# A change to a kernel

A Trainium2 kernel in raw Bass. Each change is traced through the code before it is run; then its result is given, and at the end why.

## The inputs

From the reference program:

~~~python
D_MODEL = 1024
BATCH = 1
SEQ = 256
DEPTH = 2
DEC_BATCH = 8
DEC_SEQ = 8
PAST_LEN = 2048
PAGE_SIZE = 128
N_EVEN = (DEPTH + 1) // 2
N_ODD = DEPTH // 2
N_MLA_HEADS = 8
Q_LORA = 256
KV_LORA = 256
D_NOPE = 64
D_ROPE = 32
D_V = 64
ROPE_BASE = 10000.0
MLA_SCALE = (D_NOPE + D_ROPE) ** -0.5
SWA_GROUPS = ((128, 1), (512, 4), (2048, 16))
N_SWA_GROUPS = 3
SWA_HEADS_PER_GROUP = 4
N_SWA_HEADS = N_SWA_GROUPS * SWA_HEADS_PER_GROUP
SWA_HEAD_DIM = 128
SWA_SCALE = SWA_HEAD_DIM ** -0.5
N_BUCKETS = 32
MAX_DISTANCE = 2048
IN_ATTN = Q_LORA + KV_LORA + D_ROPE + 3 * N_SWA_HEADS * SWA_HEAD_DIM
OUT_ATTN = N_MLA_HEADS * D_V + SWA_HEADS_PER_GROUP * SWA_HEAD_DIM
D_CONV = D_MODEL
CONV_WIDTH = 3
N_MEM = 256
N_MEM_HEADS = 4
MEM_HEAD_DIM = D_MODEL // N_MEM_HEADS
MEM_SCALE = MEM_HEAD_DIM ** -0.5
N_KEYS = 128
N_EXPERTS = N_KEYS * N_KEYS
N_PEER_HEADS = 8
D_KEY = 256
D_KEY_HALF = D_KEY // 2
TOPK = 16
PEER_BLOCK = 128
Q_BLOCK = 128
LN_EPS = 1e-5
~~~

The reference program's inputs, by name, type and shape:

~~~text
x_prompt: float32 [1, 256, 1024]
x_sample: float32 [8, 8, 1024]
cache_mla: float32 [1, 160, 128, 288]
page_table: int32 [8, 16]
cache_swa_w128: float32 [1, 8, 128, 2, 4, 128]
cache_swa_w512: float32 [1, 8, 512, 2, 4, 128]
cache_swa_w2048: float32 [1, 8, 2048, 2, 4, 128]
state_conv: float32 [1, 8, 2, 1024]
cache_mem_kv: float32 [2, 8, 256, 2, 4, 256]
mem_prompt: float32 [1, 256, 1024]
attn_w_in: float32 [1, 1024, 5152]
mla_q_norm: float32 [1, 256]
mla_kv_norm: float32 [1, 256]
mla_w_uq: float32 [1, 256, 768]
mla_w_uk: float32 [1, 256, 8, 64]
mla_w_uv: float32 [1, 256, 8, 64]
attn_w_out: float32 [1, 1024, 1024]
rel_bias: float32 [32, 12]
conv_w_in: float32 [1, 1024, 3072]
conv_w: float32 [1, 3, 1024]
conv_w_out: float32 [1, 1024, 1024]
mem_wq: float32 [2, 1024, 1024]
mem_wk: float32 [2, 1024, 1024]
mem_wv: float32 [2, 1024, 1024]
mem_wo: float32 [2, 1024, 1024]
ln_mix_g: float32 [2, 1024]
ln_mix_b: float32 [2, 1024]
ln_mem_g: float32 [2, 1024]
ln_mem_b: float32 [2, 1024]
ln_ffn_g: float32 [2, 1024]
ln_ffn_b: float32 [2, 1024]
peer_wq: float32 [2, 1024, 2048]
peer_subkeys: float32 [2, 8, 2, 128, 128]
peer_u: float32 [2, 16384, 1024]
peer_v: float32 [2, 16384, 1024]
~~~

## The kernel

This version passes the check below. Parts that the changes do not touch are left out, as marked.

~~~python
import math
import numpy as np
import concourse.bass as bass
from concourse import mybir
from contextlib import ExitStack, contextmanager
F32 = mybir.dt.float32
I32 = mybir.dt.int32
U32 = mybir.dt.uint32
ALU = mybir.AluOpType
ACT = mybir.ActivationFunctionType
AX = mybir.AxisListType.X
ds = bass.ds
STAGES = []
P = 128
D = 1024
KC = D // P
SEQ = 256
DEC_B, DEC_S = 8, 8
T = SEQ + DEC_B * DEC_S
TILES = [(0, 128), (128, 128), (256, 64)]
# ... lines 21 to 35 left out
SWA_GROUPS = ((128, 1), (512, 4), (2048, 16))
# ... lines 37 to 63 left out
class Chain:
    def __init__(self, eng, sem, start=0):
        self.eng, self.sem, self.n, self.start = eng, sem, 0, start
    def __call__(self, ins):
        self.n += 1
        ins.then_inc(self.sem, 1)
        self.eng.wait_ge(self.sem, self.start + self.n)
class Kernel:
    def __init__(self, nc, ctx, io):
        self.nc, self.ctx, self.io = nc, ctx, io
# ... lines 74 to 80 left out
        self.first_landed = ctx.enter_context(nc.semaphore("first_landed"))
        self.query_landed = ctx.enter_context(nc.semaphore("query_landed"))
        self.table_landed = ctx.enter_context(nc.semaphore("table_landed"))
        self.queries_zeroed, self.n_zeroed = ctx.enter_context(nc.semaphore("queries_zeroed")), 0
        self.wq_landed = [ctx.enter_context(nc.semaphore(f"wq_landed{n}")) for n in range(4)]
        self.pages_ahead = ctx.enter_context(nc.semaphore("pages_ahead"))
        self.w_ahead = [ctx.enter_context(nc.semaphore(f"w_ahead{n}")) for n in range(2)]
        self.n_ahead = 0
# ... lines 89 to 91 left out
        self.copies, self.n_copied = self.plan_copies(), 0
# ... lines 93 to 96 left out
        self.ps = ctx.enter_context(nc.psum_tensor("ps", [P, 8, 512], F32))
        self.ident = self.sb(ctx, "ident", [P, P])
# ... lines 99 to 102 left out
    def sb(self, ctx, name, shape, dt=F32, side="left"):
        return ctx.enter_context(self.nc.sbuf_tensor(name, shape, dt, side=side))
    def plan_copies(self):
        io, pieces, zero_rows = self.io, [], []
        for g, (w, _) in enumerate(SWA_GROUPS):
            src, dst = io[f"cache_swa_w{w}"][0], io[f"swa_sample{g}"][0]
            rows = w - DEC_S
            step = {120: 120, 504: 504, 2040: 510}[rows]
# ... lines 111 to 114 left out
            if w > SEQ:
                ahead = io[f"swa_prompt{g}"][0, 0, 0:w - SEQ].rearrange("(i p) c h d -> p i c (h d)", p=P)
# ... lines 117 to 120 left out
        for _ in range(min(n, len(self.copies) - self.n_copied)):
# ... lines 122 to 124 left out
    def sem(self, name):
        num = self.first_sem + self.bank * self.bank_size + len(self.held)
        assert len(self.held) < self.bank_size
        self.held.append(self.nc.alloc_semaphore(name=name, num=num))
        return self.held[-1]
    @contextmanager
    def block(self):
        STAGES.append(self.held[0].name if self.held else "-")
        if self.blocks >= 2:
            first = self.first_sem + (self.bank + 1) % 3 * self.bank_size
            self.nc.sync.sem_clear(range(first, first + self.bank_size))
        with self.nc.Block() as block:
            yield block
        for handle in self.held:
            self.nc.release_semaphore(handle)
        self.held, self.bank, self.blocks = [], (self.bank + 1) % 3, self.blocks + 1
def start_stage(k):
    nc, io = k.nc, k.io
    with ExitStack() as ctx:
        zeroed = k.sem("st_zeroed")
        loaded, turned, bank_free = k.sem("st_loaded"), k.sem("st_turned"), k.sem("st_free")
        block = ctx.enter_context(k.block())
# ... lines 147 to 150 left out
        def _(sp):
            sp.dma_start(k.ident[:, :], io["ident"]).then_inc(loaded, 16)
            sp.dma_start(k.x[:, 0:2, :], io["x_prompt"][0].rearrange("(i p) d -> p i d", p=P)).then_inc(loaded, 16)
            sp.dma_start(k.x[0:64, 2, :], io["x_sample"].rearrange("b s d -> (b s) d")).then_inc(loaded, 16)
            sp.dma_start(k.first_weights, io["attn_w_in"][0][:, 0:272].rearrange("(c p) n -> p c n", p=P)).then_inc(
                k.first_landed, 16)
        @block.vector
        def _(dve):
            dve.memset(k.zeros[:, :], 0.0).then_inc(zeroed, 1)
        @block.tensor
        def _(pe):
            pe.wait_ge(loaded, 48)
            for n, (src, rows, _, _, half) in enumerate(jobs):
                wait(pe, bank_free, n - 1)
                for j in range(4):
                    c = half * 4 + j
                    last = pe.transpose(k.ps[:, n % 2, j * P:j * P + rows], src[:, c * P:(c + 1) * P],
                                        k.ident[0:rows, 0:rows])
                last.then_inc(turned, 1)
        @block.scalar
        def _(act):
            for n, (_, rows, dst, t0, half) in enumerate(jobs):
                act.wait_ge(turned, n + 1)
                bank = k.ps[:, n % 2, :].rearrange("p (j t) -> p j t", j=4)
                act.activation(dst[:, half * 4:half * 4 + 4, t0:t0 + rows], bank[:, :, 0:rows],
                               ACT.Copy).then_inc(bank_free, 1)
def gemm_stage(k, name, jobs, beside=None, copies=(), slots=2, ahead=None, room=None, first_slot=0):
    nc = k.nc
    with ExitStack() as ctx:
        ring = k.sb(ctx, name + "_w", [P, slots, KC * 512]) if room is None else room
        landed = [k.sem(f"{name}_w_landed{s}") for s in range(slots)]
        chunk_done, bank_free = k.sem(name + "_chunk_done"), k.sem(name + "_bank_free")
        block = ctx.enter_context(k.block())
# ... lines 184 to 216 left out
        def _(pe):
            for kind, aT, w, chunk, out, pairs, base in plan():
                kc = aT.shape[1]
                def product(i):
# ... lines 221 to 242 left out
                    if paired:
                        j, (t0, rows) = len(parts(kind, aT, chunk)) - 1, parts(kind, aT, chunk)[-1]
                        for c in range(kc):
                            for s in range(2):
                                mm = pe.matmul(k.ps[64 * s:64 * s + 64, 4 * s + j, 0:chunk], aT[:, c, t0:t0 + rows],
                                               chunk_view(base + 2 * i + s, kc, chunk)[:, c, :], start=(c == 0), stop=(c == kc - 1))
                                if c == kc - 1:
                                    mm.then_inc(chunk_done, 1)
# ... lines 251 to 254 left out
            def _(pool):
                beside.gpsimd(pool)
        @block.scalar
        def _(act):
            for kind, aT, w, chunk, out, pairs, base in plan():
                def evacuate(i):
                    for s in range(2):
                        n = base + 2 * i + s
                        act.wait_ge(chunk_done, n + 1)
                        ps = parts(kind, aT, chunk)
                        for j, part in enumerate(ps):
# ... lines 266 to 273 left out
                            last = act.activation(dst, src, ACT.Copy)
                        last.then_inc(bank_free, 1)
                for i in range(pairs):
                    evacuate(i)
class Ring:
    def __init__(self, k, ctx, name, slots, tile=None, first_slot=0):
        self.k, self.slots, self.ahead, self.first_slot = k, slots, 0, first_slot
        self.tile = k.sb(ctx, name + "_w", [P, slots, KC * 512]) if tile is None else tile
    def view(self, n, kc, chunk):
        return self.tile[:, (n + self.first_slot) % self.slots, 0:kc * chunk].rearrange("p (c n) -> p c n", c=kc)
    def load(self, sp, n, job, i):
# ... lines 285 to 296 stand in the diff
             for i in range(job[2].shape[1] // job[3] // 2)]
    n_out = 1 if out_job else 0
    n_mid = sum(job[2].shape[1] // job[3] // 2 for job in mid)
    turn_chunk = 2 * n_out + turn_at
    with ExitStack() as ctx:
        gain, shift = k.sb(ctx, name + "_gain", [P, D]), k.sb(ctx, name + "_shift", [P, D])
# ... lines 303 to 305 left out
        NR = ring.slots
        w_landed = [k.sem(f"{name}_w_landed{s}") for s in range(NR)]
        chunk_done, bank_free = k.sem(name + "_chunk_done"), k.sem(name + "_bank_free")
        landed, mem_landed = k.sem(name + "_landed"), k.sem(name + "_mem_landed")
        chain, var_ready = k.sem(name + "_chain"), k.sem(name + "_var")
        root_ready, x_ready = k.sem(name + "_root"), k.sem(name + "_x")
        turned, xT_ready = k.sem(name + "_turned"), k.sem(name + "_xT_ready")
        block = ctx.enter_context(k.block())
        TURN_BANKS = (3, 7)
        def parts(kind, aT, chunk):
            tokens = aT.shape[2]
# ... lines 317 to 322 stand in the diff
        def loads_of_slot(n):
            return sum(1 for m in range(first, n + 1) if m % NR == n % NR)
        @block.sync
        def _(sp):
            def load(n):
                job, i = units[n // 2]
                wait(sp, chunk_done, n - NR + 1)
                ring.load(sp, n, job, i).then_inc(w_landed[n % NR], 16)
                if n < len(copies):
                    k.copy_some(sp, copies[n])
            def load_norm():
                for dst, src in ((gain, gain_src), (shift, shift_src)):
# ... lines 335 to 340 stand in the diff
                load_norm()
            for n in range(first, 2 * len(units)):
# ... lines 343 to 348 stand in the diff
                (kind, aT, w, chunk, _), i = units[u]
                kc = aT.shape[1]
                paired = kind == "tok" and aT.shape[2] % P == 64
# ... lines 352 to 358 stand in the diff
                    wv = view(n, kc, chunk)
                    for j, part in enumerate(parts(kind, aT, chunk)):
# ... lines 361 to 370 left out
                    if not paired:
                        mm.then_inc(chunk_done, 1)
                        between(n + 1)
                if paired:
                    j, (t0, rows) = len(parts(kind, aT, chunk)) - 1, parts(kind, aT, chunk)[-1]
                    for c in range(kc):
                        for s in range(2):
                            mm = pe.matmul(k.ps[64 * s:64 * s + 64, 4 * s + j, 0:chunk], aT[:, c, t0:t0 + rows],
                                           ring.view(2 * u + s, kc, chunk)[:, c, :], start=(c == 0), stop=(c == kc - 1))
                            if c == kc - 1:
                                mm.then_inc(chunk_done, 1)
                    between(2 * u + 2)
            def turn(n):
                if n != turn_chunk:
                    return
                for n2 in range(6):
# ... lines 387 to 390 left out
                    for j in range(4):
                        c = half * 4 + j
                        mm = pe.transpose(k.ps[:, TURN_BANKS[n2 % 2], j * P:j * P + rows],
                                          k.x[0:rows, i, c * P:(c + 1) * P], k.ident[0:rows, 0:rows])
                    mm.then_inc(turned, 1)
            turn(0)
# ... lines 397 to 408 stand in the diff
                (kind, aT, w, chunk, out), i = units[u]
                for s in range(2):
                    n = 2 * u + s
                    act.wait_ge(chunk_done, n + 1)
                    ps = parts(kind, aT, chunk)
                    for j, part in enumerate(ps):
                        if kind == "tok":
                            c0 = (2 * i + s) * chunk
                            dst = out[0:part[1], j, c0:c0 + chunk]
# ... lines 418 to 424 left out
                    last.then_inc(bank_free, 1)
                    between(n + 1)
            def take_turned(n):
                if n != turn_chunk:
                    return
                for n2 in range(6):
                    i, half = divmod(n2, 2)
                    t0, rows = TILES[i]
                    act.wait_ge(turned, n2 + 1)
                    bank = k.ps[:, TURN_BANKS[n2 % 2], :].rearrange("p (j t) -> p j t", j=4)
                    act.activation(k.xT[:, half * 4:half * 4 + 4, t0:t0 + rows], bank[:, :, 0:rows],
                                   ACT.Copy).then_inc(xT_ready, 1)
            def roots(n):
                if n == 2 * n_out:
                    for i, (_, rows) in enumerate(TILES):
                        act.wait_ge(var_ready, i + 1)
                        act.activation(rstd[0:rows, i:i + 1], rstd[0:rows, i:i + 1], ACT.Sqrt).then_inc(root_ready, 1)
                take_turned(n)
# ... lines 443 to 449 stand in the diff
            wait(dve, bank_free, 2 * n_out)
            for i, (_, n) in enumerate(TILES):
                dve.scalar_tensor_tensor(out=k.x[0:n, i, :], in0=k.x[0:n, i, :], scalar=ALPHA, in1=k.h[0:n, i, :],
                                         op0=ALU.mult, op1=ALU.add).then_inc(chain, 1)
# ... lines 454 to 464 left out
            for i, (_, n) in enumerate(TILES):
                dve.wait_ge(chain, 9 + i + 1)
                dve.tensor_scalar(out=rstd[0:n, i:i + 1], in0=mv[0:n, i, 1:2], scalar1=EPS, scalar2=None,
                                  op0=ALU.add).then_inc(var_ready, 1)
# ... lines 469 to 474 left out
            for i, (_, n) in enumerate(TILES):
# ... lines 476 to 478 left out
                dve.tensor_tensor(out=k.x[0:n, i, :], in0=k.x[0:n, i, :], in1=gain[0:n, :],
                                  op=ALU.mult).then_inc(chain, 1)
# ... lines 481 to 486 stand in the diff
    _, aT, w, chunk, _ = out_job
    with ExitStack() as ctx:
        gain, shift = k.sb(ctx, name + "_gain", [P, D]), k.sb(ctx, name + "_shift", [P, D])
# ... lines 490 to 492 left out
        landed, tile_done = k.sem(name + "_landed"), k.sem(name + "_tile_done")
        half_taken, chain = k.sem(name + "_half_taken"), k.sem(name + "_chain")
        var_ready, root_ready, x_ready = k.sem(name + "_var"), k.sem(name + "_root"), k.sem(name + "_x")
        turned, xT_ready = k.sem(name + "_turned"), k.sem(name + "_xT_ready")
        block = ctx.enter_context(k.block())
        TURN_BANKS = (3, 7)
        @block.sync
        def _(sp):
            for dst, src in ((gain, gain_src), (shift, shift_src)):
                sp.dma_start(dst[:, :], bass.AP(src.tensor, src.offset, [[0, P], [1, D]])).then_inc(landed, 16)
            for n in range(queries.chunks):
                queries.load(sp, n)
        @block.tensor
        def _(pe):
            def product(i):
                t0, rows = TILES[i]
                for s in range(2):
                    if i == 0:
                        pe.wait_ge(k.w_ahead[s], ring.ahead)
# ... lines 512 to 563 left out
        def _(dve):
            link = Chain(dve, chain)
            def normalise(i):
                rows = TILES[i][1]
                x = k.x[0:rows, i, :]
                if i < 2:
                    dve.wait_ge(tile_done, i + 1)
                    for s in range(2):
                        half = x[:, 512 * s:512 * s + 512]
                        last = dve.scalar_tensor_tensor(out=half, in0=half, scalar=ALPHA, in1=k.ps[0:rows, 4 * s + i, :],
# ... lines 574 to 593 left out
def norm_stage(k, name, g, b, y=None):
    nc = k.nc
    with ExitStack() as ctx:
# ... lines 597 to 600 left out
        landed, chain, var_ready = k.sem(name + "_landed"), k.sem(name + "_chain"), k.sem(name + "_var")
        root_ready, x_ready = k.sem(name + "_root"), k.sem(name + "_x")
        turned, bank_free, stored = k.sem(name + "_turned"), k.sem(name + "_free"), k.sem(name + "_stored")
        block = ctx.enter_context(k.block())
        @block.sync
        def _(sp):
            for dst, src in ((gain, g), (shift, b)):
                sp.dma_start(dst[:, :], bass.AP(src.tensor, src.offset, [[0, P], [1, D]])).then_inc(landed, 16)
            if y is not None:
                for i, (t0, n) in enumerate(TILES):
                    sp.wait_ge(x_ready, i + 1)
                    sp.dma_start(y[i], k.x[0:n, i, :]).then_inc(stored, 16)
                sp.wait_ge(stored, 16 * len(TILES))
# ... lines 614 to 677 left out
def attend_prompt(k, name, units, cols, scale, mask_scales, beside=None, room=None):
# ... lines 679 to 689 left out
        exp_done, p_ready, chain = k.sem(name + "_exp"), k.sem(name + "_p_ready"), k.sem(name + "_chain")
        turned, pT_ready = k.sem(name + "_turned"), k.sem(name + "_pT_ready")
        o_ready, o_taken = k.sem(name + "_o_ready"), k.sem(name + "_o_taken")
        block = ctx.enter_context(k.block())
# ... lines 694 to 698 left out
            def _(sp):
                beside.sync(sp)
            @block.gpsimd
            def _(pool):
                beside.gpsimd(pool)
# ... lines 704 to 796 left out
    def __init__(self, k, qT):
        self.k, self.qT, self.heads = k, qT, qT.shape[1]
        flat = k.h[:, :, :].rearrange("p i d -> p (i d)")[:, 0:DEC_B * self.heads * PAD]
        self.tile = flat.rearrange("p (u a q) -> p u a q", u=DEC_B, a=self.heads)
    def gpsimd(self, pool):
        zeroed = self.k.queries_zeroed
        self.k.n_zeroed += 1
        pool.memset(self.tile, 0.0).then_inc(zeroed, 1)
        pool.wait_ge(zeroed, self.k.n_zeroed)
        for u in range(DEC_B):
            b = u % PACK
            pool.tensor_copy(self.tile[:, u, :, DEC_S * b:DEC_S * (b + 1)],
                             self.qT[:, :, SEQ + DEC_S * u:SEQ + DEC_S * (u + 1)])
def attend_packed(k, name, a):
    nc = k.nc
    with ExitStack() as ctx:
        H, GB = SWA_H, PACK
# ... lines 814 to 822 left out
        s_taken, max_ready, chain = k.sem(name + "_s_taken"), k.sem(name + "_max"), k.sem(name + "_chain")
        exp_done, p_turned, pT_ready = k.sem(name + "_exp"), k.sem(name + "_p_turned"), k.sem(name + "_pT_ready")
        o_taken, o_turned, out_done = k.sem(name + "_o_taken"), k.sem(name + "_o_turned"), k.sem(name + "_out_done")
        block = ctx.enter_context(k.block())
# ... lines 827 to 979 left out
    def __init__(self, k, ctx):
        self.k = k
        self.wuq = k.sb(ctx, "qs_wuq", [P, 2, MLA_H * (NOPE + ROPE)])
        self.wsw = k.sb(ctx, "qs_wsw", [P, 2, MLA_H, ROPE])
        self.wuk = k.sb(ctx, "qs_wuk", [P, 2, MLA_H * NOPE])
        self.csT = k.sb(ctx, "qs_csT", [ROPE, 2, T])
    def load(self, sp):
        k, io = self.k, self.k.io
# ... lines 988 to 995 left out
    nc, io = k.nc, k.io
# ... lines 997 to 1004 left out
        landed, squares, chain = k.sem("lt_landed"), k.sem("lt_squares"), k.sem("lt_chain")
        ms_ready, root_ready, rows_ready = k.sem("lt_ms_ready"), k.sem("lt_root"), k.sem("lt_rows")
        turned, bank_free, stored = k.sem("lt_turned"), k.sem("lt_free"), k.sem("lt_stored")
        block = ctx.enter_context(k.block())
# ... lines 1009 to 1076 left out
    io = k.io
# ... lines 1078 to 1080 left out
    for g, (w, _) in enumerate(SWA_GROUPS):
# ... lines 1082 to 1095 left out
    nc, io = k.nc, k.io
# ... lines 1097 to 1102 left out
        turned, uk_ready = k.sem("qs_turned"), k.sem("qs_uk")
        made, taken = k.sem("qs_made"), k.sem("qs_taken")
        rmade, rchain, rtaken = k.sem("qs_rope_made"), k.sem("qs_rope_chain"), k.sem("qs_rope_taken")
        lmade, ltaken, cleared = k.sem("qs_lat_made"), k.sem("qs_lat_taken"), k.sem("qs_cleared")
        block = ctx.enter_context(k.block())
        cqT = e["cqT"]
        @block.sync
        def _(sp):
            sp.dma_start(e["mask"][:, :, :], io["causal"]).then_inc(mask_landed, 16)
            k.copy_some(sp, 8)
            sp.wait_ge(mask_landed, 16)
# ... lines 1114 to 1159 left out
        def _(pool):
            pool.memset(e["qrp"][:, :, :, :], 0.0).then_inc(cleared, 1)
# ... lines 1162 to 1180 left out
    nc, io = k.nc, k.io
    with ExitStack() as ctx:
        wuv = e["wuv"]
        made, taken = k.sem("mv_made"), k.sem("mv_taken")
        block = ctx.enter_context(k.block())
        @block.tensor
        def _(pe):
            for pair in range(4):
                for half in range(2):
                    for c in range(2):
                        mm = pe.matmul(k.ps[64 * half:64 * half + 64, pair, 0:T], wuv[:, c, 2 * pair + half, :],
                                       e["olatT"][:, c, 2 * pair + half, :], start=(c == 0), stop=(c == 1))
                mm.then_inc(made, 1)
        @block.scalar
        def _(act):
            for pair in range(4):
                act.wait_ge(made, pair + 1)
                act.activation(e["oT"][:, pair, :], k.ps[:, pair, 0:T], ACT.Copy).then_inc(taken, 1)
class BiasByDistance:
    def __init__(self, k, ctx, first_loads, stage_queries, find_rows):
        self.k, self.first_loads, self.stage_queries, self.find_rows = k, first_loads, stage_queries, find_rows
        both = k.sb(ctx, "bs_hot_by_dist", [P, 3, N_DIST])
        self.hot, self.byd = both[0:N_BUCKETS + 1], both[64:64 + SWA_H]
        self.rel = k.sb(ctx, "bs_rel", [N_BUCKETS + 1, 12])
        self.filled, self.landed = k.sem("bs_filled"), k.sem("bs_landed")
        self.made, self.taken = k.sem("bs_made"), k.sem("bs_taken")
        self.chunks = [(g, c, min(512, N_DIST - c)) for g in range(3) for c in range(0, N_DIST, 512)]
# ... lines 1208 to 1210 left out
        k, io = self.k, self.k.io
# ... lines 1212 to 1220 left out
    def sync(self, sp):
        k, io = self.k, self.k.io
        sp.dma_start(self.hot[:, :, :], io["bucket_hot"]).then_inc(self.landed, 16)
        sp.wait_ge(self.filled, 1)
        sp.dma_start(self.rel[0:N_BUCKETS, :], io["rel_bias"]).then_inc(self.landed, 16)
        self.first_loads(sp)
        k.copy_some(sp, 16)
    def tensor(self, pe, u):
        for n in self.of_unit(u):
            if n == 0:
                pe.wait_ge(self.landed, 32)
            g, c0, w = self.chunks[n]
            wait(pe, self.taken, n - 1)
            pe.matmul(self.k.ps[64:64 + SWA_H, 2 + n % 2, 0:w], self.rel[:, 4 * g:4 * g + 4], self.hot[:, g, c0:c0 + w],
                      start=True, stop=True).then_inc(self.made, 1)
    def scalar(self, act, u):
        for n in self.of_unit(u):
            g, c0, w = self.chunks[n]
            act.wait_ge(self.made, n + 1)
            act.activation(self.byd[:, g, c0:c0 + w], self.k.ps[64:64 + SWA_H, 2 + n % 2, 0:w],
                           ACT.Copy).then_inc(self.taken, 1)
# ... lines 1242 to 1244 left out
    def __init__(self, k, Bp, Bs):
        self.k, self.Bp, self.Bs = k, Bp, Bs
        self.zeroed = k.sem("bs_zeroed")
# ... lines 1248 to 1277 left out
    def __init__(self, begin, sem, due, ahead=None, queries=None):
        self.begin, self.sem, self.due, self.ahead, self.queries = begin, sem, due, ahead, queries
    def sync(self, sp):
        self.begin(sp)
        if self.ahead:
            self.ahead(sp)
        sp.wait_ge(self.sem, self.due)
    def gpsimd(self, pool):
        if self.queries:
            self.queries(pool)
    def tensor(self, pe, u):
        pass
    def scalar(self, act, u):
        pass
# ... lines 1292 to 1294 left out
        turned, taken = k.sem(name + "_turned"), k.sem(name + "_taken")
        block = ctx.enter_context(k.block())
        if stores:
            @block.sync
            def _(sp):
                stores(sp)
        @block.tensor
        def _(pe):
            for n, (srcs, rows, dst) in enumerate(jobs):
                wait(pe, taken, n - 3)
                for j, src in enumerate(srcs):
                    mm = pe.transpose(k.ps[0:src.shape[1], n % 4, j * P:j * P + rows], src, k.ident[0:rows, 0:rows])
                mm.then_inc(turned, 1)
        @block.scalar
        def _(act):
            for n, (srcs, rows, dst) in enumerate(jobs):
                act.wait_ge(turned, n + 1)
                src = k.ps[0:srcs[0].shape[1], n % 4, :].rearrange("p (j t) -> p j t", j=4)[:, 0:len(srcs), 0:rows]
                act.activation(dst, src, ACT.Copy).then_inc(taken, 1)
def even_mixer(k, oT, out_job, rooms):
    nc, io = k.nc, k.io
# ... lines 1316 to 1337 left out
            e["ring"] = k.sb(rooms, "e_ring", [P, 4 * KC * 512], side="right")
# ... lines 1339 to 1385 left out
    units = []
# ... lines 1387 to 1402 left out
        ring, part = e["ring"], 4 * PAGE_ROW
# ... lines 1404 to 1411 left out
        io, landed = self.k.io, self.k.table_landed
# ... lines 1413 to 1450 left out
    nc, io = k.nc, k.io
# ... lines 1452 to 1455 left out
        slots = latent.parts + [more[:, i] for i in range(2)]
# ... lines 1457 to 1462 left out
        half = PAST // 2
# ... lines 1464 to 1467 left out
        landed = [k.sem(f"mls_landed{i}") for i in range(6)]
# ... lines 1469 to 1471 left out
        max_ready, exp_done, chain = k.sem("mls_max"), k.sem("mls_exp"), k.sem("mls_chain")
        p_turned, pT_ready, v_used = k.sem("mls_p_turned"), k.sem("mls_pT_ready"), k.sem("mls_v_used")
        o_taken, o_turned, out_done = k.sem("mls_o_taken"), k.sem("mls_o_turned"), k.sem("mls_out_done")
        block = ctx.enter_context(k.block())
# ... lines 1476 to 1497 left out
        def _(pool):
            pool.memset(mask[64:128, :], DISALLOWED).then_inc(masked, 1)
            for n in range(7, 4 * DEC_B, 2):
                wait(pool, v_used, n - PAGE_PARTS + 1)
                latent.gather_part(pool, n, slot(n), gathered[(n - 5) // 2 % GATHERING])
# ... lines 1503 to 1651 left out
def load_window_keys(k, sp, room, u, part, slot):
    c0, n = ((0, 5 * P), (5 * P, 4 * P), (9 * P, 4 * P))[part]
# ... lines 1654 to 1658 left out
    io = k.io
    ring, vcache, vnew = room["ring"], room["values"], room["new"]
# ... lines 1661 to 1702 left out
class Memory:
    def __init__(self, k, ctx, layer, front=None):
        io, n = k.io, f"m{layer}"
# ... lines 1706 to 1710 left out
        self.weights = kv.rearrange("p (c n) -> p c n", c=KC)
        self.kv = kv.rearrange("p (i n) -> p i n", i=2)
        self.T = mem.rearrange("p (c n) -> p c n", c=KC)
# ... lines 1714 to 1718 left out
class ExpertRoom:
    chunks = 4
    def __init__(self, k, ctx, layer):
        self.k, self.layer = k, layer
        self.S = ctx.enter_context(k.nc.sbuf_tensor(f"p{layer}e_S", [P, N_KEYS, T - P], F32, side="right"))
        self.flat = self.S[:, :, :].rearrange("p a t -> p (a t)")
        n = KC * 512
        self.wq = [self.flat[:, i * n:(i + 1) * n].rearrange("p (c n) -> p c n", c=KC) for i in range(4)]
        self.memory_keys = self.flat[:, 0:2 * n].rearrange("p (u a m) -> p u a m", u=4, a=2 * MEM_H)
        self.memory_values = self.flat[:, 2 * n:4 * n].rearrange("p (u i d) -> p u i d", u=4, i=2)
        self.ring = self.flat[:, 4 * n:6 * n].rearrange("p (a n) -> p a n", a=2)
# ... lines 1730 to 1732 left out
def memory_attention(k, memory, ring, experts):
    nc, io, layer = k.nc, k.io, memory.layer
    n_ = f"m{layer}"
    qT, oT, mkv = memory.qT, memory.oT, memory.kv
    with ExitStack() as ctx:
# ... lines 1738 to 1744 left out
        def load_ahead(sp):
            for u in range(4):
                load_keys(sp, u, u).then_inc(k.mem_keys_landed[u], 16)
            for u in range(4):
                load_values(sp, u, u).then_inc(k.mem_values_landed[u], 16)
        with ExitStack() as c1:
# ... lines 1751 to 1754 left out
            units = []
# ... lines 1756 to 1768 left out
        with ExitStack() as c1:
# ... lines 1770 to 1778 left out
            attend_packed(k, n_ + "s", {
# ... lines 1780 to 1787 left out
                "scores": scores, "values": lambda slot, kk, h: cache[:, slot, kk, h * MEM_D:(h + 1) * MEM_D],
                "shared_bank": None, "evacuations": [(0, 0, 0, N_MEM, 0)], "bias": None, "scale": MEM_SCALE, "turn_banks": (2, 3), "out": out,
# ... lines 1790 to 1875 stand in the diff
    CHUNKS, BLOCKS, QB = 4, 4, 5
    STEPS = N_KEYS
# ... lines 1878 to 1881 left out
    TAIL = 2 * D
    EXP_AT, TURN_AT, DOTS_AT, LAST_SPREAD, LAG = 66, 69, 126, 126, 1
    VALUES_FROM = LAST_SPREAD - 2 * NV - 4
    SCORES = [(0, c) for c in range(CHUNKS)] + [(i, c) for c in range(CHUNKS) for i in (1, 2)]
# ... lines 1886 to 1890 left out
    with ExitStack() as ctx:
# ... lines 1892 to 1908 left out
        cut = STEPS * TD
# ... lines 1910 to 1917 left out
        half = cut_off(2 * HK).bitcast(U32).rearrange("p (a n) -> p a n", a=2)
# ... lines 1919 to 1932 left out
        landed, sub_landed = k.sem(name + "_landed"), k.sem(name + "_sub_landed")
# ... lines 1934 to 1936 left out
        chain, chosen = k.sem(name + "_chain"), k.sem(name + "_chosen")
# ... lines 1938 to 1948 left out
        block = ctx.enter_context(k.block())
# ... lines 1950 to 2004 left out
        def _(dve):
            link = Chain(dve, chain)
# ... lines 2007 to 2026 left out
            def halves(i, c):
                n, g0, order = TILES[i][1], BLOCKS * c, SCORES.index((i, c))
# ... lines 2029 to 2034 left out
            def choose(i, n):
# ... lines 2036 to 2058 left out
                for a in range(2):
                    last = dve.tensor_tensor(out=hots[a], in0=iota[0:n, 0:TOPK].unsqueeze(1).to_broadcast([n, HK, TOPK]),
# ... lines 2061 to 2064 left out
                for a in range(2):
                    hot4 = (cand, cand2)[a][0:n]
                    last = dve.tensor_tensor(out=hot4, in0=hot4,
# ... lines 2068 to 2251 left out
        def _(pe):
            def query(b, t0, n):
                done = b if t0 == 0 else CHUNKS * BLOCKS + b
# ... lines 2255 to 2274 left out
            def step(i):
# ... lines 2276 to 2349 left out
def decode_step(nc, io):
    with ExitStack() as ctx:
# ... lines 2352 to 2357 left out
        with ExitStack() as c1:
# ... lines 2359 to 2361 left out
            memory = Memory(k, c1, 0)
            with ExitStack() as c2:
                joined_stage(k, "nx0", begun, attention_out, norm_of["mix"][0],
                             mid=[memory.keys, memory.values], last=[memory.queries], turn_at=2, memT=memory.T,
                             copies=(0, 0, 0, 2, 0, 3, 0, 3))
# ... lines 2367 to 2369 left out
            memory_attention(k, memory, ring, room)
            out_norm_stage(k, "nm0", ring, memory.out, norm_of["mem"][0], room)
        front = k.sb(ctx, "front", [P, 11 * D])
        peer(k, 0, room, front, io["mem_wk"][1])
        rooms.close()
        with ExitStack() as c1:
            memory = Memory(k, c1, 1, front)
            with ExitStack() as c2:
                cT = k.sb(c2, "c_convT", [P, 8, T])
                ring = Ring(k, c2, "nx1", 3)
# ... lines 2380 to 2391 stand in the diff
            room = ExpertRoom(k, rooms, 1)
            ring = Ring(k, c1, "nm1", 2, room.ring)
            memory_attention(k, memory, ring, room)
            out_norm_stage(k, "nm1", ring, memory.out, norm_of["mem"][1], room)
# ... lines 2396 to 2398 left out
        with ExitStack() as c1:
            block = c1.enter_context(k.block())
            @block.scalar
            def _(act):
                k.copy_some(act, len(k.copies))
                act.wait_ge(k.copied, 16 * len(k.copies))
def constants():
    pos = np.concatenate([np.arange(SEQ), np.tile(PAST + np.arange(DEC_S), DEC_B)]).astype(np.float32)
    half = ROPE // 2
# ... lines 2408 to 2427 left out
def layouts(inputs):
# ... lines 2429 to 2434 left out
    near, mid, far = (inputs[f"cache_swa_w{w}"][0] for w, _ in SWA_GROUPS)
# ... lines 2436 to 2452 left out
for _g, (_w, _) in enumerate(SWA_GROUPS):
# ... lines 2454 to 2457 left out
def kernel(**inputs):
# ... lines 2459 to 2463 left out
    arrays, io = {}, {}
    named = {n: _np.ascontiguousarray(inputs[n]) for n in INPUTS}
# ... lines 2466 to 2468 left out
        del named[n]
    named["peer_uT"] = _np.ascontiguousarray(
# ... lines 2471 to 2476 stand in the diff
        io[n] = nc.dram_tensor("in_" + n, a.shape, _mybir.dt.from_np(a.dtype), kind="ExternalInput").ap()
    for n, shape in OUTPUTS:
        io[n] = nc.dram_tensor("out_" + n, shape, _mybir.dt.float32, kind="ExternalOutput").ap()
    for n, shape in SCRATCH:
        io[n] = nc.dram_tensor("scratch_" + n, shape, _mybir.dt.float32, kind="Internal").ap()
# ... lines 2482 to 2484 left out
~~~

## The check

Each version is built for the chip and then run in the instruction-level simulator with its race detector on. The run must end, and the outputs must be finite and agree with the reference within bounds. A version can fail by a data race, a semaphore race, a deadlock, NaN or inf, wrong values, a read of memory that it has not written, or a refusal by the build. The simulator fills memory that was never written with NaN and refuses most reads of bytes that still belong to an earlier tile.

## Change 1, to the kernel above

~~~diff
--- before.py
+++ after.py
@@ -285,12 +285,22 @@
         (_, aT, w, chunk, _) = job
         src = w[:, (2 * i + n % 2) * chunk:(2 * i + n % 2 + 1) * chunk].rearrange("(c p) n -> p c n", p=P)
         return sp.dma_start(self.view(n, aT.shape[1], chunk), src)
-    def load_ahead(self, sp, job):
+    def turn_to(self, n):
+        self.next_slot = (n + self.first_slot) % self.slots
+    def load_ahead(self, sp, job, free=None):
         self.k.n_ahead += 16
-        self.ahead = self.k.n_ahead
+        self.next_ahead = self.k.n_ahead
+        kept, self.first_slot = self.first_slot, self.first_slot if free is None else self.next_slot
+        if free is None:
+            self.ahead = self.next_ahead
         for n in range(2):
+            if free:
+                free(n)
             self.load(sp, n, job, 0).then_inc(self.k.w_ahead[n], 16)
-def joined_stage(k, name, ring, out_job, norm, mid=(), last=(), turn_at=0, memT=None, copies=(), head=None):
+        self.first_slot = kept
+    def begin_next(self):
+        self.ahead, self.first_slot = self.next_ahead, self.next_slot
+def joined_stage(k, name, ring, out_job, norm, mid=(), last=(), turn_at=0, memT=None, copies=(), head=None, beside=None, next_job=None):
     nc = k.nc
     gain_src, shift_src = norm
     units = [(job, i) for job in ([out_job] if out_job else []) + list(mid) + list(last)
@@ -317,6 +327,7 @@
             if kind == "tok":
                 return [(t0, min(P, tokens - t0)) for t0 in range(0, tokens, P)]
             return list(range(chunk // P))
+        head_due = k.n_ahead
         first = 1 if head is not None else 2 if ring.ahead else 0
         def view(n, kc, chunk):
             return head if head is not None and n == 0 else ring.view(n, kc, chunk)
@@ -335,6 +346,8 @@
                     sp.dma_start(dst[:, :], bass.AP(src.tensor, src.offset, [[0, P], [1, D]])).then_inc(landed, 16)
             if not out_job:
                 load_norm()
+            if beside:
+                beside.sync(sp)
             if memT is not None and head is None:
                 sp.dma_start(memT[:, :, :], k.io["mem_T"]).then_inc(mem_landed, 16)
             if first and out_job:
@@ -343,6 +356,16 @@
                 load(n)
                 if n == 1 and out_job:
                     load_norm()
+            if next_job:
+                done = 2 * len(units)
+                ring.turn_to(done)
+                ring.load_ahead(sp, next_job, lambda n: sp.wait_ge(chunk_done, done - NR + n + 1))
+            if beside:
+                beside.sync_last(sp)
+        if beside:
+            @block.gpsimd
+            def _(pool):
+                beside.gpsimd(pool)
         @block.tensor
         def _(pe):
             def product(u, between):
@@ -352,7 +375,7 @@
                 for s in range(2):
                     n = 2 * u + s
                     if n < first:
-                        pe.wait_ge(k.w_ahead[n], k.n_ahead if head is not None else ring.ahead)
+                        pe.wait_ge(k.w_ahead[n], head_due if head is not None else ring.ahead)
                     else:
                         pe.wait_ge(w_landed[n % NR], 16 * loads_of_slot(n))
                     wait(pe, bank_free, n - 1)
@@ -397,12 +420,16 @@
             for u in range(len(units)):
                 if u == n_out and n_mid and memT is not None:
                     if head is not None:
-                        pe.wait_ge(k.w_ahead[1], k.n_ahead)
+                        pe.wait_ge(k.w_ahead[1], head_due)
                     else:
                         pe.wait_ge(mem_landed, 16)
                 if u == n_out + n_mid:
                     pe.wait_ge(xT_ready, 6)
+                    if beside:
+                        beside.tensor(pe)
                 product(u, turn)
+            if beside:
+                beside.tensor_last(pe, bank_free, 2 * len(units))
         @block.scalar
         def _(act):
             def evacuate(u, between):
@@ -443,7 +470,11 @@
             if not out_job:
                 roots(0)
             for u in range(len(units)):
+                if beside and u == n_out + n_mid:
+                    beside.scalar(act)
                 evacuate(u, roots)
+            if beside:
+                beside.scalar_last(act)
         @block.vector
         def _(dve):
             count = 0
@@ -481,6 +512,8 @@
                 dve.wait_ge(chain, count + 2 * i + 2)
                 dve.tensor_tensor(out=k.x[0:n, i, :], in0=k.x[0:n, i, :], in1=shift[0:n, :],
                                   op=ALU.add).then_inc(x_ready, 1)
+            if beside:
+                beside.vector(dve, bank_free, 2 * (n_out + n_mid))
 def out_norm_stage(k, name, ring, out_job, norm, queries):
     nc = k.nc
     gain_src, shift_src = norm
@@ -1790,86 +1823,93 @@
                 "value_order": [0, 1], "value_part": lambda kk: 0,
                 "ahead": lambda sp: ring.load_ahead(sp, memory.out),
             })
-def odd_mixer(k, prod, cT, ring, out_job):
-    nc, io = k.nc, k.io
-    with ExitStack() as ctx:
-        with ExitStack() as c1:
-            up = k.sb(c1, "c_up", [P, 8, SEQ + 2])
-            us = k.sb(c1, "c_us", [P, 8, DEC_B, DEC_S + 2])
-            state = k.sb(c1, "c_state", [2 * DEC_B, D])
-            taps = k.sb(c1, "c_taps", [3, D])
-            tapT = k.sb(c1, "c_tapT", [P, 8, 3])
-            tail = k.sb(c1, "c_tail", [P, 8, 32])
-            tail_tok = k.sb(c1, "c_tail_tok", [18, D])
-            landed, turned, taken = k.sem("c_landed"), k.sem("c_turned"), k.sem("c_taken")
-            zeroed, u_ready, chain = k.sem("c_zeroed"), k.sem("c_u_ready"), k.sem("c_chain")
-            tail_ready, tail_turned, tail_taken = k.sem("c_tail_ready"), k.sem("c_tail_turned"), k.sem("c_tail_taken")
-            stored = k.sem("c_stored")
-            block = c1.enter_context(k.block())
-            @block.sync
-            def _(sp):
-                sp.dma_start(state[:, :], io["state_conv"][0].rearrange("b s d -> (b s) d")).then_inc(landed, 16)
-                sp.dma_start(taps[:, :], io["conv_w"][0]).then_inc(landed, 16)
-                ring.load_ahead(sp, out_job)
-                sp.wait_ge(tail_taken, 2)
-                sp.dma_start(io["conv_prompt"][0, 0], tail_tok[0:2, :]).then_inc(stored, 16)
-                sp.dma_start(io["conv_sample"][0].rearrange("b s d -> (b s) d"), tail_tok[2:18, :]).then_inc(stored, 16)
-                sp.wait_ge(stored, 32)
-            @block.gpsimd
-            def _(pool):
-                pool.memset(up[:, :, 0:2], 0.0).then_inc(zeroed, 1)
-            @block.tensor
-            def _(pe):
-                pe.wait_ge(landed, 32)
-                for c in range(8):
-                    pe.transpose(k.ps[:, 0, 16 * c:16 * c + 16], state[:, c * P:(c + 1) * P], k.ident[0:16, 0:16])
-                for c in range(8):
-                    mm = pe.transpose(k.ps[:, 1, 4 * c:4 * c + 3], taps[:, c * P:(c + 1) * P], k.ident[0:3, 0:3])
-                mm.then_inc(turned, 1)
-                pe.wait_ge(tail_ready, 1)
-                for c in range(8):
-                    mm = pe.transpose(k.ps[0:18, 2 + c // 4, (c % 4) * P:(c % 4 + 1) * P], tail[:, c, 0:18], k.ident[:, :])
-                mm.then_inc(tail_turned, 1)
-            @block.scalar
-            def _(act):
-                act.wait_ge(turned, 1)
-                act.activation(us[:, :, :, 0:2], k.ps[:, 0, 0:128].rearrange("p (c b s) -> p c b s", c=8, b=DEC_B),
-                               ACT.Copy).then_inc(taken, 1)
-                act.activation(tapT[:, :, :], k.ps[:, 1, 0:32].rearrange("p (c s) -> p c s", c=8)[:, :, 0:3],
-                               ACT.Copy).then_inc(taken, 1)
-                act.wait_ge(tail_turned, 1)
-                for half in range(2):
-                    act.activation(tail_tok[:, half * 512:(half + 1) * 512], k.ps[0:18, 2 + half, :],
-                                   ACT.Copy).then_inc(tail_taken, 1)
-            @block.vector
-            def _(dve):
-                dve.tensor_tensor(out=up[:, :, 2:], in0=prod[:, 8:16, 0:SEQ], in1=prod[:, 16:24, 0:SEQ],
-                                  op=ALU.mult).then_inc(u_ready, 1)
-                for c in range(8):
-                    dve.tensor_tensor(out=us[:, c, :, 2:],
-                                      in0=prod[:, 8 + c, SEQ:T].rearrange("p (b s) -> p b s", b=DEC_B),
-                                      in1=prod[:, 16 + c, SEQ:T].rearrange("p (b s) -> p b s", b=DEC_B),
-                                      op=ALU.mult).then_inc(u_ready, 1)
-                dve.wait_ge(u_ready, 9)
-                dve.wait_ge(zeroed, 1)
-                dve.wait_ge(taken, 2)
-                dve.tensor_copy(tail[:, :, 0:2], up[:, :, SEQ:SEQ + 2])
-                dve.tensor_copy(tail[:, :, 2:18].rearrange("p c (b s) -> p c b s", b=DEC_B),
-                                us[:, :, :, DEC_S:DEC_S + 2]).then_inc(tail_ready, 1)
-                n = 0
-                for step in range(3):
-                    for c in range(8):
-                        w = tapT[:, c, step:step + 1]
-                        outs = (cT[:, c, 0:SEQ], cT[:, c, SEQ:T].rearrange("p (b s) -> p b s", b=DEC_B))
-                        ins = (up[:, c, step:step + SEQ], us[:, c, :, step:step + DEC_S])
-                        for o, i_ in zip(outs, ins):
-                            if step == 0:
-                                last = dve.tensor_scalar(out=o, in0=i_, scalar1=w, scalar2=None, op0=ALU.mult)
-                            else:
-                                last = dve.scalar_tensor_tensor(out=o, in0=i_, scalar=w, in1=o, op0=ALU.mult, op1=ALU.add)
-                    last.then_inc(chain, 1)
-                    dve.wait_ge(chain, step + 1)
-                dve.tensor_tensor(out=cT[:, :, :], in0=cT[:, :, :], in1=prod[:, 0:8, :], op=ALU.mult).then_inc(chain, 1)
+class Convolution:
+    def __init__(self, k, ctx, prod, cT):
+        self.k, self.prod, self.cT = k, prod, cT
+        self.up = k.sb(ctx, "c_up", [P, 8, SEQ + 2])
+        self.us = k.sb(ctx, "c_us", [P, 8, DEC_B, DEC_S + 2])
+        self.state = k.sb(ctx, "c_state", [2 * DEC_B, D])
+        self.taps = k.sb(ctx, "c_taps", [3, D])
+        self.tapT = k.sb(ctx, "c_tapT", [P, 8, 3])
+        self.tail = k.sb(ctx, "c_tail", [P, 8, 32])
+        self.tail_tok = k.sb(ctx, "c_tail_tok", [18, D])
+        self.landed, self.turned, self.taken = k.sem("c_landed"), k.sem("c_turned"), k.sem("c_taken")
+        self.zeroed, self.u_ready, self.chain = k.sem("c_zeroed"), k.sem("c_u_ready"), k.sem("c_chain")
+        self.tail_ready, self.tail_turned, self.tail_taken = k.sem("c_tail_ready"), k.sem("c_tail_turned"), k.sem("c_tail_taken")
+        self.stored = k.sem("c_stored")
+    def sync(self, sp):
+        io = self.k.io
+        sp.dma_start(self.state[:, :], io["state_conv"][0].rearrange("b s d -> (b s) d")).then_inc(self.landed, 16)
+        sp.dma_start(self.taps[:, :], io["conv_w"][0]).then_inc(self.landed, 16)
+    def sync_last(self, sp):
+        io = self.k.io
+        sp.wait_ge(self.tail_taken, 2)
+        sp.dma_start(io["conv_prompt"][0, 0], self.tail_tok[0:2, :]).then_inc(self.stored, 16)
+        sp.dma_start(io["conv_sample"][0].rearrange("b s d -> (b s) d"), self.tail_tok[2:18, :]).then_inc(self.stored, 16)
+        sp.wait_ge(self.stored, 32)
+    def gpsimd(self, pool):
+        pool.memset(self.up[:, :, 0:2], 0.0).then_inc(self.zeroed, 1)
+    def tensor(self, pe):
+        k = self.k
+        pe.wait_ge(self.landed, 32)
+        for c in range(8):
+            pe.transpose(k.ps[:, 3, 16 * c:16 * c + 16], self.state[:, c * P:(c + 1) * P], k.ident[0:16, 0:16])
+        for c in range(8):
+            mm = pe.transpose(k.ps[:, 7, 4 * c:4 * c + 3], self.taps[:, c * P:(c + 1) * P], k.ident[0:3, 0:3])
+        mm.then_inc(self.turned, 1)
+        pe.wait_ge(self.taken, 2)
+    def tensor_last(self, pe, chunk_free, done):
+        k = self.k
+        pe.wait_ge(self.tail_ready, 1)
+        pe.wait_ge(chunk_free, done)
+        for c in range(8):
+            mm = pe.transpose(k.ps[0:18, c // 4, (c % 4) * P:(c % 4 + 1) * P], self.tail[:, c, 0:18], k.ident[:, :])
+        mm.then_inc(self.tail_turned, 1)
+    def scalar(self, act):
+        k = self.k
+        act.wait_ge(self.turned, 1)
+        act.activation(self.us[:, :, :, 0:2], k.ps[:, 3, 0:128].rearrange("p (c b s) -> p c b s", c=8, b=DEC_B),
+                       ACT.Copy).then_inc(self.taken, 1)
+        act.activation(self.tapT[:, :, :], k.ps[:, 7, 0:32].rearrange("p (c s) -> p c s", c=8)[:, :, 0:3],
+                       ACT.Copy).then_inc(self.taken, 1)
+    def scalar_last(self, act):
+        act.wait_ge(self.tail_turned, 1)
+        for half in range(2):
+            act.activation(self.tail_tok[:, half * 512:(half + 1) * 512], self.k.ps[0:18, half, :],
+                           ACT.Copy).then_inc(self.tail_taken, 1)
+    def vector(self, dve, chunk_taken, before):
+        up, us, prod, cT, tail = self.up, self.us, self.prod, self.cT, self.tail
+        link = Chain(dve, self.chain)
+        dve.wait_ge(self.zeroed, 1)
+        dve.wait_ge(self.taken, 2)
+        for half in range(2):
+            c0, kept = 4 * half, 8 * half
+            dve.wait_ge(chunk_taken, before + 2 * half + 2)
+            dve.tensor_tensor(out=up[:, c0:c0 + 4, 2:], in0=prod[:, kept:kept + 4, 0:SEQ], in1=prod[:, kept + 4:kept + 8, 0:SEQ],
+                              op=ALU.mult)
+            for c in range(4):
+                last = dve.tensor_tensor(out=us[:, c0 + c, :, 2:],
+                                         in0=prod[:, kept + c, SEQ:T].rearrange("p (b s) -> p b s", b=DEC_B),
+                                         in1=prod[:, kept + 4 + c, SEQ:T].rearrange("p (b s) -> p b s", b=DEC_B), op=ALU.mult)
+            link(last)
+            for step in range(3):
+                for c in range(c0, c0 + 4):
+                    w = self.tapT[:, c, step:step + 1]
+                    outs = (cT[:, c, 0:SEQ], cT[:, c, SEQ:T].rearrange("p (b s) -> p b s", b=DEC_B))
+                    ins = (up[:, c, step:step + SEQ], us[:, c, :, step:step + DEC_S])
+                    for o, i_ in zip(outs, ins):
+                        if step == 0:
+                            last = dve.tensor_scalar(out=o, in0=i_, scalar1=w, scalar2=None, op0=ALU.mult)
+                        else:
+                            last = dve.scalar_tensor_tensor(out=o, in0=i_, scalar=w, in1=o, op0=ALU.mult, op1=ALU.add)
+                link(last)
+        dve.tensor_copy(tail[:, :, 0:2], up[:, :, SEQ:SEQ + 2])
+        dve.tensor_copy(tail[:, :, 2:18].rearrange("p c (b s) -> p c b s", b=DEC_B),
+                        us[:, :, :, DEC_S:DEC_S + 2]).then_inc(self.tail_ready, 1)
+        for half in range(2):
+            dve.wait_ge(chunk_taken, before + 4 + half + 1)
+            link(dve.tensor_tensor(out=cT[:, 4 * half:4 * half + 4, :], in0=cT[:, 4 * half:4 * half + 4, :],
+                                   in1=prod[:, 16 + 4 * half:20 + 4 * half, :], op=ALU.mult))
 def peer(k, layer, room, front, next_keys=None):
     nc, io, name = k.nc, k.io, f"p{layer}e"
     H2 = 2 * PEER_H
@@ -2380,12 +2420,13 @@
                 conv_out = ("tok", cT, io["conv_w_out"][0], 512, k.h)
                 with ExitStack() as c3:
                     prod = k.sb(c3, "c_prod", [P, 24, T])
+                    convolution = Convolution(k, c3, prod, cT)
                     joined_stage(k, "nf0", ring, None, norm_of["ffn"][0], mid=[memory.keys],
                                  last=[("feat", k.xT, io["conv_w_in"][0], 512,
                                         prod[:, :, :].rearrange("p a t -> p (a t)"))],
                                  turn_at=1, memT=memory.T, copies=(0, 0, 2, 2, 2, 2, 2, 1),
-                                 head=memory.weights)
-                    odd_mixer(k, prod, cT, ring, conv_out)
+                                 head=memory.weights, beside=convolution, next_job=conv_out)
+                    ring.begin_next()
                 joined_stage(k, "nx1", ring, conv_out, norm_of["mix"][1],
                              mid=[memory.values], last=[memory.queries], turn_at=1,
                              copies=(0, 0, 2, 2, 2, 2))
@@ -2471,6 +2512,8 @@
         inputs["peer_u"].reshape(DEPTH, N_KEYS, N_KEYS, KC, P).transpose(0, 1, 4, 3, 2))
     named["peer_subT"] = _np.ascontiguousarray(inputs["peer_subkeys"].reshape(DEPTH, 2 * PEER_H, N_KEYS, P)
                                                .transpose(0, 3, 1, 2))
+    order = [8 + n for n in range(4)] + [16 + n for n in range(4)] + [12 + n for n in range(4)] + [20 + n for n in range(4)] + list(range(8))
+    named["conv_w_in"] = _np.ascontiguousarray(inputs["conv_w_in"].reshape(-1, D, 24, P)[:, :, order].reshape(-1, D, 24 * P))
     named["mem_T"] = _np.ascontiguousarray(inputs["mem_prompt"][0].T.reshape(KC, P, N_MEM).transpose(1, 0, 2))
     for n, a in named.items():
         arrays["in_" + n] = a
~~~

### Trace

**1. Hunks in order.**
- `Ring`: `turn_to`, `load_ahead(..., free)` and `begin_next` set `next_slot`, `next_ahead`, `first_slot`; DMAs go to ring slots on `w_ahead`.
- `joined_stage`: new arguments `beside`, `next_job`; `head_due` is captured early.
- SP body: `beside.sync`, the next job's two loads, `sync_last`; a GpSimd body is added.
- PE body: the `w_ahead` waits use `head_due`; `beside.tensor` (banks 3, 7) and `tensor_last` (banks 0, 1) are added.
- ACT and DVE bodies: `beside.scalar`, `scalar_last`, and `vector` on `bank_free`.
- `odd_mixer` becomes `Convolution`: 10 `c_` semaphores, 7 SBUF tensors, `prod` indices changed.
- `decode_step`: one block fewer, then `ring.begin_next()`.
- Host: columns of `conv_w_in` permuted in 128-wide blocks.

**2. Ring slots in nf0.** `Ring(k, c2, "nx1", 3)` gives NR=3 and first_slot=0. The eight entries of `copies` and 3072/512/2 = 3 conv units fit one memory unit plus three: 8 chunks. With `head`, first=1, so loads run 1..7 into slots 1,2,0,1,2,0,1. Then done=8 and next_slot = 8%3 = 2.

The next job's n=0 goes to slot (0+2)%3 = 2, last read by chunk 5; the wait is `chunk_done` ≥ 8-3+0+1 = 6, which chunk 5 supplies. n=1 goes to slot 0, last read by chunk 6; the wait is 7. Chunk 7 is in slot 1 and is not touched. Does temporarily moving `first_slot` disturb nf0's own views? `self.first_slot = kept` restores it before any other body is traced, and `ring.ahead` stays old because `free` is given. Both are closed.

**3. nx1 reads.** `begin_next` runs after nf0's block closes, setting ahead and first_slot=2. In nx1 first=2; PE chunk 0 waits on `w_ahead[0]` and views slot 2, chunk 1 waits on `w_ahead[1]` and views slot 0. Load n=2 goes to (2+2)%3 = slot 1, chunk 7's slot from the finished block. Load n=3 goes to slot 2 after chunk_done 1. `w_landed` is indexed by n%NR on both sides, so the rotation does not matter to its count. The paired path also uses `ring.view`, which carries first_slot.

**4. Can the `w_ahead` waits be met by the wrong increment?** nf0's waits want `head_due`; the new loads raise the same semaphores by 16. Chunk 0 waits on `w_ahead[0]`, and `pe.wait_ge(k.w_ahead[1], head_due)` stands before the memory unit. Both precede chunk_done 6, on which SP waits before issuing the new loads. Without `head_due` the body would have read the raised `n_ahead`; it is captured before the SP body. No semaphore race follows.

**5. PSUM at the state transposes.** At u = 0+1, PE passes `xT_ready` 6, meaning ACT has emptied the turned banks 3 and 7. The transposes of `state` and `taps` then write banks 3 and 7 after `landed` 32, which is both DMAs in full. `mm.then_inc(self.turned, 1)` sits on the last transpose; PE matmuls complete in program order, as the Trainium skill's TensorE page states. ACT reads both, `taken` becomes 2, and PE waits for 2 before chunks 2 and 3 can write those banks.

ACT reaches `beside.scalar` after evacuating unit 0 and taking the turned tiles, exactly what PE awaits through `xT_ready`. There is no cycle. The read of bank 7 takes columns 4c..4c+2, the three written ones; the gap column is excluded by `[:, :, 0:3]`.

**6. PSUM at the tail.** `tensor_last` waits for `tail_ready` and `bank_free` 8, so every chunk is evacuated before banks 0 and 1 are rewritten. Eight transposes of [128,18] fill 18 partitions × 512 in each bank. ACT waits `tail_turned`, copies both, and SP waits `tail_taken` 2 before the stores. Of `bank_free`, DVE's tail needs only 6, so PE's later wait cannot be what DVE awaits.

**7. Index map.** Order places original blocks 8–11, 16–19, 12–15, 20–23, 0–3, 4–7. Those are chunks 2 to 7, landing in prod 0:4, 4:8, 8:12, 12:16, 16:20, 20:24, if the left-out evacuation keeps its old chunk order, as the old code's indices needed.
- Half 0: kept=0, prod[0:4]·prod[4:8] is old 8–11 times 16–19, after bank_free 2+2 = 4: chunks 2 and 3.
- Half 1: kept=8, prod[8:12]·prod[12:16] is 12–15 times 20–23, after 6.
- Gate: prod[16:20] after 2+4+1 = 7, prod[20:24] after 8.

The values match the old `prod[:, 8:16]`, `[16:24]` and `[0:8]`. The order list has 4+4+4+4+8 = 24 entries, and the reshape returns to 3072 columns.

**8. DVE hazards.** The old code incremented `u_ready` on all nine products; the new code increments only on the last, through `link(last)`. Is `up` then covered? The Vector queue is strict FIFO, and the held increment belongs to the last instruction of five; DRAIN alone does not make reads safe, but a wait on a later instruction's completion (the skill's VectorE page counts even one intervening op as sufficient) follows here. Each step is linked before the next reads cT. The tail copies follow the last link, so `up` and `us` are complete. `zeroed` and `taken` 2 are waited first, covering up[0:2], us[0:2] and tapT. Chain counts: 4 per half, then 2, total 10, from a fresh semaphore.

The gate multiplies cT in place after half 1's step-2 link. tail columns 18–31 are unwritten and unread.

**9. Deadlock sweep.** SP: state DMAs, loads 1..7, waits 6 and 7, then tail_taken. PE needs nothing from SP after load 7. DVE finishes the norm before `vector`, so x_ready for the turn is not delayed. GpSimd waits on nothing; its memset is in SBUF, which is legal.

**10. Resources.** Semaphores in one bank: 13 of the stage plus 10 is 23, against `assert len(self.held) < self.bank_size`; bank_size is left out. All are allocated before the block, in the same bank, and released by it.

SBUF: the convolution's tensors, 8256+2560+4096+4096+96+1024+4096 = 24224 bytes, now coexist with gain and shift, 8192 bytes, and small statistics. The visible terms (front 45056, prod 30720, cT 10240, ring 49152, x and h about 12288 each, xT 10240, ident 512) bring about 202912 against about 212992. Permanent tensors in lines left out prevent a total, so neither space nor bank_size closes.

**11. Weighing.** No ordering or value fault was met. The riskiest access is the early load into slots 2 and 0 while nf0 still multiplies; `sp.wait_ge(chunk_done, done - NR + n + 1)` closes it. What remains is a build refusal over space or the semaphore bank, on unseen lines. The forecast is a pass.

Verdict before the run: it passes the check (chance of passing: 83 in 100).

### Result

The version passed the check. It also gave the right result on a Trainium2 chip.

## Why change 1 passed

A near version deadlocked:

~~~text
DeadlockException: Deadlock detected!
simulate(): machine quiescent with 17 timeline(s) still parked — deadlock:
  core 0 I-13610: parked on SemWait { wait: SyncWait { sync_type: semaphore, id: 229, ant_name: Some("nf0_chunk_done"), wait_mode: sem_ge_imm, wait_value: Some(1), wait_reg: None }, receive_overhead_ns: 0 }
  core 0 I-13642: parked on SemWait { wait: SyncWait { sync_type: semaphore, id: 123, ant_name: Some("w_ahead1"), wait_mode: sem_ge_imm, wait_value: Some(64), wait_reg: None }, receive_overhead_ns: 12 }
[cut]
~~~

From that version to this one:

~~~diff
--- before.py
+++ after.py
@@ -328,4 +328,5 @@
                 return [(t0, min(P, tokens - t0)) for t0 in range(0, tokens, P)]
             return list(range(chunk // P))
+        head_due = k.n_ahead
         first = 1 if head is not None else 2 if ring.ahead else 0
         def view(n, kc, chunk):
@@ -375,5 +376,5 @@
                     n = 2 * u + s
                     if n < first:
-                        pe.wait_ge(k.w_ahead[n], k.n_ahead if head is not None else ring.ahead)
+                        pe.wait_ge(k.w_ahead[n], head_due if head is not None else ring.ahead)
                     else:
                         pe.wait_ge(w_landed[n % NR], 16 * loads_of_slot(n))
@@ -420,5 +421,5 @@
                 if u == n_out and n_mid and memT is not None:
                     if head is not None:
-                        pe.wait_ge(k.w_ahead[1], k.n_ahead)
+                        pe.wait_ge(k.w_ahead[1], head_due)
                     else:
                         pe.wait_ge(mem_landed, 16)
~~~

The place most easily broken is the count at which PE takes the head. `ring.load_ahead(sp, next_job, ...)` runs while the SP body is built and executes `self.k.n_ahead += 16`; the PE body is built later. `head_due = k.n_ahead`, taken before both, keeps the old count.

The near version read `k.n_ahead` in the PE body. Its message parks an instruction on `w_ahead1` at 64; `head_due` would then have been 48. With `n_out` = 0, the wait of hunk 3 is met at u = 0 before any product, so that instruction is likely PE's. The load that would bring 64 is the next job's, behind `sp.wait_ge(chunk_done, done - NR + n + 1)`, that is `chunk_done` 6 and 7 when done is 8. PE waits for the load and SP for PE's chunks. The other printed wait, `nf0_chunk_done` at 1, fits SP's load of chunk 3 or ACT's first evacuation; the message does not say which. Hunk 2 has the same fault on `w_ahead[0]`; it would have held PE next (not run).

The rule is from the code: a Python count read at build time for a wait on the earlier loads must be read before the call that raises it. The simulator pass and the chip result agree.

The trace in hindsight. Step 4 decided it: it saw that the body "would have read the raised `n_ahead`" and named the early capture, though not the deadlock that follows. Step 5 has one false phrase: evacuating unit 0 is "exactly what PE awaits through `xT_ready`". `turn_chunk` is 2·0+1 = 1, so `xT_ready` reaches 6 after chunk 0 alone; chunk 1's evacuation, `bank_free` 2, is not awaited there. Bank 7's safety then rests on the left-out `memory.keys`, whose parts step 5 never asked for. Step 2's eight chunks lean on it too, step 7 on the left-out evacuation. The recounts hold: 23 semaphores, 24224 and 202912 bytes, chain 10. The result settles step 10's doubts on space and `bank_size`.

To carry over. When a prefetch is moved into a stage whose engine bodies are built one after another, check each wait value read from a shared Python counter: if the wait is for the earlier loads, it must be captured before the body that raises the counter.
